# A change to a kernel

A Trainium2 kernel in raw Bass. Each change is traced through the code before it is run; then its result is given, and at the end why.

## The inputs

From the reference program:

~~~python
D_MODEL = 1024
BATCH = 1
SEQ = 256
DEPTH = 1
PLE_DIM = 256
D_FF = 2816
FFN_RES_WEIGHT = 0.5
NORM_EPS = 1e-6
Q_BLOCK = 128
MLA_HEADS = 8
MLA_NOPE = 64
MLA_ROPE = 32
MLA_QK = MLA_NOPE + MLA_ROPE
MLA_V = 64
Q_LORA = 384
KV_LORA = 256
ROPE_BASE = 10000.0
SB_HEADS = 8
SB_HEAD_DIM = 64
SB_WIDTH = SB_HEADS * SB_HEAD_DIM
MLA_WIDTH = MLA_HEADS * MLA_V
COL_CQ = Q_LORA
COL_CKV = KV_LORA
COL_KROPE = MLA_ROPE
COL_SB = 3 * SB_WIDTH
COL_GATES = 2 * D_MODEL
IN_COLS = COL_CQ + COL_CKV + COL_KROPE + COL_SB + COL_GATES
SPLITS = list(np.cumsum([COL_CQ, COL_CKV, COL_KROPE, COL_SB])[:])
CHUNK = 64
EPS = 1e-6
N_HEADS = 16
N_KV_HEADS = 4
HEAD_DIM = 64
ROPE_DIM = HEAD_DIM // 4
ROPE_THETA = 500000.0
IDX_HEADS = 8
IDX_DIM = 64
TOPK_MAX = 256
SSD_D_INNER = 2 * D_MODEL
SSD_HEAD_DIM = 64
SSD_HEADS = SSD_D_INNER // SSD_HEAD_DIM
SSD_GROUPS = 4
SSD_STATE = 128
SSD_CONV = 4
SSD_XBC = SSD_D_INNER + 2 * SSD_GROUPS * SSD_STATE
N_EXPERT_GROUPS = 4
EXPERTS_PER_GROUP = 8
def setup_inputs(seed=0):
    out = dict(first_inputs(seed))
    for name, value in second_inputs(seed + 1).items():
        if name != "x":
            out[name + "_2"] = value
    return out
def setup_inputs(seed=0):
    import zlib
    import numpy as np
    out = dict(_drawn_inputs(seed))
    spreads = {}
    factors = {'ffn1_norm': 2.852,
     'mix_norm': 2.894,
     'q_latent_norm': 5.7,
     'kv_latent_norm': 4.305,
     'q_head_norm': 6.384,
     'k_head_norm': 5.091,
     'ffn2_norm': 3.634,
     'ple_norm': 45.32,
     'q_norm_2': 41.453,
     'k_norm_2': 45.699,
     'idx_k_norm_2': 15.123,
     'conv_b_2': 3.037,
     'ssd_norm_2': 26.608,
     'b_route_group_2': 31.72,
     'b_route_expert_2': 32.536,
     'd_skip_2': 2.889,
     'ffn_norm_2': 8.0}
    for name, (base, spread) in spreads.items():
        noise = np.random.default_rng([zlib.crc32(name.encode()), seed]).standard_normal(out[name].shape)
        drawn = base * np.exp(spread * noise) if base else spread * noise
        out[name] = __import__('jax').numpy.asarray(drawn.astype(out[name].dtype))
    for name, factor in factors.items():
        out[name] = (out[name] * factor).astype(out[name].dtype)
    return out
~~~

## The kernel

This version passes the check below. Parts that the changes do not touch are left out, as marked.

~~~python
from contextlib import ExitStack
import numpy as np
import concourse.bass as bass
from concourse import mybir
ALU = mybir.AluOpType
ACT = mybir.ActivationFunctionType
F32 = mybir.dt.float32
F32R = mybir.dt.float32r
I32 = mybir.dt.int32
AX = mybir.AxisListType.X
P = 128
T = 256
NT = T // P
D = 1024
KD = D // P
# ... lines 16 to 26 left out
NX = (DI + 2 * SG * SN) // P
TAPS = 4
NE, EG, EPG, EH = 32, 4, 8, 256
# ... lines 30 to 45 left out
SLAB = 2048
# ... lines 47 to 78 left out
def two_blocks(nc, a, out):
    with ExitStack() as ctx:
        def sb(name, shape, dt=F32, scope=ctx):
            return scope.enter_context(nc.sbuf_tensor("sb_" + name, shape, dt))
        bank = [ctx.enter_context(nc.psum_tensor(f"bank{i}", [P, 512], F32)) for i in range(8)]
# ... lines 84 to 116 left out
        def S(name):
            sem = place.get(name, (name, 0))[0]
            if sem not in sems:
                sems[sem] = ctx.enter_context(nc.semaphore(sem))
            return sems[sem]
        def reach(name, count):
            base = place.get(name, (name, 0))[1]
            return S(name), count + base if base else count
# ... lines 125 to 127 left out
        X = sb("X", [P, NT, D])
        Uh = sb("Uh", [P, KD, T], F32R)
        Ul = sb("Ul", [P, KD, T], F32R)
        xn = sb("xn", [P, NT, D])
# ... lines 132 to 138 left out
        zero = sb("zero", [P, 512], F32R)
# ... lines 140 to 151 left out
        ident = const("ident")
        stat_at = {}
        def stat(name, n):
# ... lines 155 to 157 left out
            at, _ = stat_at[name]
# ... lines 159 to 170 left out
        def gcol(name, i):
            return G[:, gain_at[name] + i:gain_at[name] + i + 1]
# ... lines 173 to 231 left out
        with ExitStack() as p3:
            PICK = sb("PICK", [P, NT, EG + 1, P], F32R, p3)
            PICKT = sb("PICKT", [P, EG + 1, T], F32R, p3)
            SUh = sb("SUh", [P, KD, EG, P], F32R, p3)
            SUl = sb("SUl", [P, KD, EG, P], F32R, p3)
# ... lines 237 to 240 left out
            XNh = sb("XNh", [P, NT, D], F32R, p3)
# ... lines 242 to 245 left out
        XNl = Ul[:].rearrange("p (t c) n -> p t (c n)", t=NT)
# ... lines 247 to 251 left out
        slab_of, slabs, loops = {}, [], {}
# ... lines 253 to 321 left out
        def part_cols(i):
            kc, ncol = slabs[i][1:] if i not in range_of_loops else (2, SLAB // 2)
            return [slice(lo * ncol, hi * ncol) for lo, hi in parts(kc)]
        def load(sp, i, q=None, src=None):
# ... lines 326 to 333 left out
            kc, ncol = (src.shape[1], src.shape[2]) if src is not None else slabs[i][1:]
            src = slabs[i][0] if src is None else src
            for h, (lo, hi) in enumerate(parts(kc)):
                if i >= NSLOT or q is not None:
                    n = h + 1 if part_cols(i) == part_cols(i - NSLOT) else 2
                    sp.wait_ge(*reach("lo_done", 2 * (i - NSLOT) + n + (0 if q is None else q * 6)))
                dst = raw[:, i % NSLOT, lo * ncol:hi * ncol].rearrange("p (k n) -> p k n", n=ncol)
                sp.dma_start(dst, src[:, lo:hi]).then_inc(S(f"raw_full{i % NSLOT}{h}"), 16)
        def split_hi(i, q=None):
            off = 0 if q is None else q
            for h, c in enumerate(part_cols(i)):
                if h == 0 and (i >= NSLOT or q is not None):
                    nc.scalar.wait_ge(*reach("slab_used", i - NSLOT + 1 + 3 * off))
# ... lines 347 to 349 left out
                nc.scalar.activation(whi[:, i % NSLOT, c], raw[:, i % NSLOT, c], ACT.Copy).then_inc(S("hi_done"), 1)
        def split_lo(i, q=None):
            off = 0 if q is None else q
            for h, c in enumerate(part_cols(i)):
                nc.vector.wait_ge(*reach("hi_done", 2 * i + h + 1 + 6 * off))
                nc.vector.tensor_tensor(wlo[:, i % NSLOT, c], raw[:, i % NSLOT, c], whi[:, i % NSLOT, c].bitcast(F32),
                                        ALU.subtract).then_inc(S("lo_done"), 1)
# ... lines 357 to 367 left out
        def used(eng, name, k=0):
            eng.wait_ge(*reach("slab_used", slab_of[name] + k + 1))
        pe, act, dve, pool = nc.tensor, nc.scalar, nc.vector, nc.gpsimd
        owner = [None] * 8
        def claim(b, sem, count):
            if owner[b] is not None:
                pe.wait_ge(*reach(owner[b][0], owner[b][1]))
            owner[b] = (sem, count)
        def mm3(o, lh, ll, rh, rl, start, stop):
            pe.matmul(o, lh, rh, start=start, stop=False, skip_group_check=True)
            pe.matmul(o, lh, rl, start=False, stop=False, skip_group_check=True)
            return pe.matmul(o, ll, rh, start=False, stop=stop, skip_group_check=True)
        def wslab(i, kc, ncol):
            sl = i % NSLOT
            v = lambda w: w[:, sl, 0:kc * ncol].rearrange("p (k n) -> p k n", n=ncol)
            return v(whi), v(wlo)
        fresh = []
        def chunk_order(kc, outs, xh):
            if fresh and xh is fresh[0][2]:
                stage, step, _ = fresh.pop()
                for k in range(kc):
                    pe.wait_ge(*reach(stage, k // step + 1))
                    for n in outs:
                        yield k, n
            else:
                for n in outs:
                    for k in range(kc):
                        yield k, n
        def by_feature(i, b, xh, xl, kc, ncol, k0=0, n0=0, n1=None, start=True, stop=True):
            wh, wl = wslab(i, kc, ncol)
            n1 = ncol // P if n1 is None else n1
            for k, n in chunk_order(kc, range(n0, n1), xh):
                f = slice(n * P, (n + 1) * P)
# ... lines 401 to 410 stand in the diff
            return last
        def need(name):
            pe.wait_ge(*reach("lo_done", 2 * slab_of[name] + 2))
            return slab_of[name]
        def act_norm(nm, ready, gain):
            for t in range(NT):
                act.wait_ge(*reach(ready[0], ready[1 + t]))
                act.activation(xn[:, t], X[:, t], ACT.Square, accum_out=stat("norm", 4)[:, t:t + 1]).then_inc(S(nm + "_ss"), 1)
            for j in range(KD // 2):
                act.wait_ge(*reach(nm + "_tr", j + 1))
                for c in range(2):
                    act.activation(Uh[:, 2 * j + c], bank[4 + j][:, c * T:(c + 1) * T], ACT.Copy,
                                   scale=gcol(gain, 2 * j + c)).then_inc(S(nm + "_hi"), 1)
# ... lines 424 to 435 left out
        def dve_norm(nm, gain):
            for t in range(NT):
                dve.wait_ge(*reach(nm + "_r", t + 1))
                dve.tensor_scalar(xn[:, t], X[:, t], stat("norm", 4)[:, 2 + t:3 + t], None, ALU.mult).then_inc(S(nm + "_xn"), 1)
            for j in range(KD // 2):
                dve.wait_ge(*reach(nm + "_hi", 2 * j + 2))
                for c in range(2):
                    dve.scalar_tensor_tensor(Ul[:, 2 * j + c], bank[4 + j][:, c * T:(c + 1) * T], gcol(gain, 2 * j + c),
                                             Uh[:, 2 * j + c].bitcast(F32), ALU.mult, ALU.subtract).then_inc(S(nm + "_lo"), 1)
# ... lines 445 to 456 left out
        def pe_ffn(nm, n):
# ... lines 458 to 463 left out
            def up(i, g, q=None):
                off = 0 if q is None else 3 * q
                for j, done in enumerate(("_silu", "_mul")):
# ... lines 467 to 469 left out
                    by_feature(g + j, 4 + j, Uh, Ul, KD, 256).then_inc(S("slab_used"), 1)
            def down(i, g, q=None, last=False):
                hh_, hl_ = (hh, hl) if not last else (hh_last, hl_last)
                pe.wait_ge(*reach("lo_done", 2 * (g + 1 + (0 if q is None else 3 * q))))
# ... lines 474 to 483 left out
                m.then_inc(S("slab_used"), 1)
# ... lines 485 to 491 left out
        def act_ffn(nm, n):
            b = slab_of[nm]
            def silu(i, used_by):
                act.wait_ge(*reach("slab_used", used_by))
# ... lines 496 to 509 left out
        def dve_ffn(nm, n):
            b = slab_of[nm]
            def mul(i, used_by):
                dve.wait_ge(*reach("slab_used", used_by))
# ... lines 514 to 528 left out
            for t in range(NT):
                for half in range(2):
                    if 2 * t + half < 3:
                        dve.wait_ge(*reach(nm + "_acc", 2 * t + half + 1))
                    else:
                        dve.wait_ge(*reach("slab_used", b + 3 * n))
# ... lines 535 to 537 left out
        def pool_ffn(nm, n):
            b = slab_of[nm]
            def hidden(i, first=False, last=False):
                hh_, hl_ = (hh, hl) if not last else (hh_last, hl_last)
                pool.wait_ge(*reach(nm + "_mul", i + 1))
                if not first and not last:
                    pool.wait_ge(*reach("slab_used", i * 3 + b + 2))
                pool.tensor_tensor(hh_[:, :], sgh[:, 1], zero[:, :].bitcast(F32), ALU.add).then_inc(S(nm + "_hh"), 1)
                pool.wait_ge(*reach(nm + "_hh", i + 1))
                pool.tensor_tensor(hl_[:, :], sgh[:, 1], hh_[:, :].bitcast(F32), ALU.subtract).then_inc(S(nm + "_h"), 1)
            hidden(0, True)
            with pool.Fori(1, n - 1) as i:
                hidden(i)
            hidden(n - 1, False, True)
        def runs(eng, body, n):
            for g in range(n // EPG):
                end = g == n // EPG - 1
                body(g * EPG, g, 0)
                body(g * EPG + 1, g, 1)
                with eng.Fori(2, EPG - end) as e:
# ... lines 558 to 564 stand in the diff
                    last = pe.transpose(bank[3][:, c * P:(c + 1) * P], sgh[:, 1, c * P:(c + 1) * P], ident)
# ... lines 566 to 572 stand in the diff
                wh, wl = wslab(i, 2, D)
                for half in range(2):
                    c = slice(half * 512, (half + 1) * 512)
                    for k in range(2):
                        f = slice(k * P, (k + 1) * P)
                        m = mm3(bank[6 + half][:, :], hh[:, f], hl[:, f], wh[:, k, c], wl[:, k, c], first and k == 0, k == 1)
                m.then_inc(S("slab_used"), 1)
            def put_back(s, parts):
                for n_, part in enumerate(parts):
                    t, half = divmod(part, 2)
                    if n_ == 0 and part == 0:
                        pe.wait_ge(*reach("y_lo", 2 * s + 2))
                    if part < 3:
                        if s:
                            pe.wait_ge(*reach("put_ev", 4 * s - 3 + (3, 1, 2)[part]))
                    else:
                        pe.wait_ge(*reach("put_ev", 4 * s + 1))
                    c, tk = slice(half * 512, (half + 1) * 512), slice(t * P, (t + 1) * P)
                    u = slot_set(s)
                    pe.matmul(bank[part % 3][:, :], PICKT[:, u, tk], Yh[:, c], start=True, stop=False, skip_group_check=True)
                    pe.matmul(bank[part % 3][:, :], PICKT[:, u, tk], Yl[:, c], start=False, stop=True,
                              skip_group_check=True).then_inc(S("put"), 1)
            def body(E, g, kind):
# ... lines 596 to 603 stand in the diff
                project(1, b, E, u)
                again = kind == 1 and g > 0
                if again:
                    put_back(g - 1 + s0, (0, 1, 2))
                down(b + 1, E, kind == 1)
                if again:
                    put_back(g - 1 + s0, (3,))
                if kind == 3:
                    turn(E + 1)
                    down(b - 1, E + 1, False)
                    put_back(g + s0, (0, 1, 2, 3))
            runs(pe, body, n)
        def act_experts(b, n, e0, s0):
            def copy_out(s):
                for half in range(2):
                    if s:
                        act.wait_ge(*reach("put", 4 * s))
                    act.activation(Yh[:, half * 512:(half + 1) * 512], bank[6 + half][:, :], ACT.Copy).then_inc(S("y_hi"), 1)
            def copy_put(s):
                for part in range(4):
# ... lines 624 to 626 left out
                    act.activation(PUT[:, part], bank[part % 3][:, :], ACT.Copy).then_inc(S("put_ev"), 1)
            def body(E, g, kind):
                first = isinstance(E, int) and E == 0
                if first:
                    act.wait_ge(*reach("slab_used", b + 1))
                else:
                    act.wait_ge(*reach("slab_used", b + 3 * E))
                if not first or e0:
                    act.wait_ge(*reach("moe_mul", E + e0))
# ... lines 636 to 642 left out
                if kind == 0 and not first:
                    act.wait_ge(*reach("slab_used", b + 3 * E + 2))
# ... lines 645 to 647 left out
                act.wait_ge(*reach("moe_t", E + e0 + 1))
                act.activation(hh[:, 0:T], bank[3][:, 0:T], ACT.Copy).then_inc(S("moe_hh"), 1)
                if more:
                    split_hi(b + 4, E)
                else:
                    act.wait_ge(*reach("slab_used", b + 3 * n))
# ... lines 654 to 656 left out
        def dve_experts(b, n, e0, s0):
            def low_out(s):
                for half in range(2):
                    dve.wait_ge(*reach("y_hi", 2 * s + half + 1))
                    c = slice(half * 512, (half + 1) * 512)
                    dve.tensor_tensor(Yl[:, c], bank[6 + half][:, :], Yh[:, c].bitcast(F32), ALU.subtract).then_inc(S("y_lo"), 1)
            def body(E, g, kind):
                first = isinstance(E, int) and E == 0
                dve.wait_ge(*reach("slab_used", (b + 2) if first else b + 1 + 3 * E))
                dve.wait_ge(*reach("moe_silu", E + e0 + 1))
# ... lines 667 to 677 left out
                dve.wait_ge(*reach("moe_hh", E + e0 + 1))
                dve.tensor_tensor(hl[:, 0:T], bank[3][:, 0:T], hh[:, 0:T].bitcast(F32), ALU.subtract).then_inc(S("moe_h"), 1)
# ... lines 680 to 719 left out
        def dve_rope(nm, buf, H, lo, half, cos, sin):
# ... lines 721 to 728 left out
            dve.tensor_tensor(x1, m[0], m[1], ALU.subtract).then_inc(S(nm + "_turn"), 1)
            dve.tensor_tensor(x2, m[2], m[3], ALU.add).then_inc(S(nm + "_turn"), 1)
        def pe_attention(nm, H, qt, kt, v):
            for i in range(-1, H + 3):
                if i + 1 < H:
# ... lines 734 to 737 left out
                    pe.matmul(b[:, P:3 * P], qt(n)[:, P:T], kt(n), start=False, stop=True,
                              skip_group_check=True).then_inc(S(nm + "_s"), 1)
# ... lines 740 to 746 left out
                if i >= 3:
# ... lines 748 to 754 left out
                    pe.matmul(o[:, P:T], v(h, 1), aw[:, 3 + h % 2, T:3 * P], start=False, stop=True,
                              skip_group_check=True).then_inc(S(nm + "_av"), 1)
        def dve_attention(nm, H, bias, scale, outh, outl):
            mx, nmx, sm, rs = (stat(f"att_{k}", 32) for k in range(4))
            for i in range(H + 5):
                if i < H:
# ... lines 761 to 763 left out
                    for t, (lo, hi) in enumerate(((0, P), (P, 3 * P))):
                        dve.tensor_tensor_reduce(out=aw[:, i % 3, lo:hi], in0=bank[i % 3][:, lo:hi], in1=bias[:, lo:hi],
                                                 scale=1.0, scalar=-3e38, op0=ALU.add, op1=ALU.max,
                                                 accum_out=mx[:, 2 * i + t:2 * i + t + 1]).then_inc(S(nm + "_mx"), 1)
                    dve.wait_ge(*reach(nm + "_mx", 2 * i + 2))
                    dve.tensor_scalar(nmx[:, 2 * i:2 * i + 2], mx[:, 2 * i:2 * i + 2], -scale, None,
# ... lines 770 to 779 left out
                if h >= 0 and h % 2 == 1:
                    dve.wait_ge(*reach(nm + "_ohi", h // 2 + 1))
                    dve.tensor_tensor(outl[:, h // 2], bank[5 + (h // 2) % 2][:, 0:T], outh[:, h // 2].bitcast(F32),
                                      ALU.subtract).then_inc(S(nm + "_olo"), 1)
        def act_attention(nm, H, scale, outh):
            nmx, sm = stat("att_1", 32), stat("att_2", 32)
            for i in range(H + 5):
                if i < H:
                    act.wait_ge(*reach(nm + "_nm", i + 1))
                    for t, (lo, hi) in enumerate(((0, P), (P, 3 * P))):
                        act.activation(aw[:, i % 3, lo:hi], aw[:, i % 3, lo:hi], ACT.Exp, bias=nmx[:, 2 * i + t:2 * i + t + 1],
                                       scale=scale, accum_out=sm[:, 2 * i + t:2 * i + t + 1]).then_inc(S(nm + "_exp"), 1)
                if 2 <= i < H + 2:
                    h = i - 2
                    act.wait_ge(*reach(nm + "_pt", h + 1))
                    if h >= 2:
                        act.wait_ge(*reach(nm + "_av", h - 1))
                    act.activation(aw[:, 3 + h % 2, :], bank[3 + h % 2][:, 0:3 * P], ACT.Copy).then_inc(S(nm + "_ptc"), 1)
                h = i - 4
                if h >= 0 and h % 2 == 1:
                    act.wait_ge(*reach(nm + "_av", h + 1))
                    act.activation(outh[:, h // 2], bank[5 + (h // 2) % 2][:, 0:T], ACT.Copy).then_inc(S(nm + "_ohi"), 1)
        gate2_bank = (7, 4, 7, 0, None, None, 6, 7)
        def xbc_bank(j):
            return (2, 3, 5, 6)[j] if j < 4 else 7
        awf = aw[:, :].rearrange("p a n -> p (a n)")
        def EM(n):
            return awf[:, n % 4 * 512:(n % 4 + 1) * 512]
        rt_at = {}
        def rt(name, n):
            if name not in rt_at:
                rt_at[name] = sum(v[1] for v in rt_at.values()), n
            at, _ = rt_at[name]
            assert at + n <= 3 * 384
            return awf[:, at:at + n]
        def overflow(eng):
            return nc.values_load(OV[0:1, 0:1], engines=[eng.engine], min_val=0, max_val=1,
                                  skip_runtime_bounds_check_because="VectorE writes 0 or 1")
        def first_expert(eng):
            return nc.values_load(OV[0:1, 1:2], engines=[eng.engine], min_val=0, max_val=NE - EPG,
# ... lines 820 to 833 left out
        def _(sp):
# ... lines 835 to 857 left out
        def _(_e):
# ... lines 859 to 864 left out
            for t in range(NT):
                act.wait_ge(*reach(f"ld_x{t}", 16))
                act.activation(xn[:, t], X[:, t], ACT.Square, accum_out=stat("norm", 4)[:, t:t + 1]).then_inc(S("n1_ss"), 1)
            act.wait_ge(*reach("gains", 2))
            for j in range(KD // 2):
                act.wait_ge(*reach("n1_tr", j + 1))
                for c in range(2):
                    act.activation(Uh[:, 2 * j + c], bank[4 + j][:, c * T:(c + 1) * T], ACT.Copy,
                                   scale=gcol("ffn1_norm", 2 * j + c)).then_inc(S("n1_hi"), 1)
# ... lines 874 to 897 left out
            for j, (nm, dst) in enumerate((("sq", sqT), ("sk", skT))):
                for i in range(2):
                    hi_upto(f"{nm}{i}")
                    used(act, f"{nm}{i}")
                    act.activation(dst[:, 2 * i:2 * i + 2].rearrange("p c n -> p (c n)"), bank[3 + 2 * j + i][:, :], ACT.Copy,
                                   scale=0.125 if nm == "sq" else 1.0).then_inc(S("sqk_ev"), 1)
# ... lines 904 to 1025 left out
            def conv_first(j):
                act.wait_ge(*reach("xb_ev", 3 * j + 1))
                for c in range(2):
                    ch = 2 * j + c
                    act.activation(XC[:, ch], sgh[:, j % 2, c * T:(c + 1) * T], ACT.Identity, bias=gcol("conv_b_2", ch),
                                   scale=gcol("conv_w_2", (TAPS - 1) * NX + ch)).then_inc(S("xb_ev"), 1)
# ... lines 1032 to 1053 left out
            for i in range(H2 + 5):
                if i < H2:
                    act.wait_ge(*reach("dsa_nm", i + 1))
                    for t, (lo, hi) in enumerate(((0, P), (P, 3 * P))):
                        act.activation(aw[:, i % 3, lo:hi], aw[:, i % 3, lo:hi], ACT.Exp, bias=nmx[:, 2 * i + t:2 * i + t + 1],
                                       scale=HD ** -0.5, accum_out=sm[:, 2 * i + t:2 * i + t + 1]).then_inc(S("dsa_exp"), 1)
# ... lines 1060 to 1088 left out
            for j in range(8):
                act.wait_ge(*reach("xs_tr", j + 1))
                act.activation(XS[:, :, j * 256:(j + 1) * 256], tok(j % 4, 256), ACT.Copy).then_inc(S("xs_ev"), 1)
            act.wait_ge(*reach("bt_tr", 1))
            act.activation(BTM[:].rearrange("p g n -> p (g n)"), bank[4][:, :], ACT.Copy).then_inc(S("bt_ev"), 1)
            act.wait_ge(*reach("acs", 2))
            act.activation(ssm[:, 7], ssm[:, 7], ACT.Exp).then_inc(S("ee"), 1)
            act.activation(ssm[:, 9], ssm[:, 5], ACT.Exp).then_inc(S("ee"), 1)
            def side_out(u):
# ... lines 1098 to 1101 left out
                act.activation(dst.rearrange("p c n -> p (c n)"), bank[7][:, :], ACT.Copy).then_inc(S("side_ev"), 1)
            for u in range(8):
                if u < 6:
                    hi_upto(f"wa{u}" if u < 4 else f"g{u}")
                for k in range(2):
                    n = 2 * u + k
                    act.wait_ge(*reach("seg", n + 1))
                    act.activation(EM(n), EM(n), ACT.Exp).then_inc(S("seg_e"), 1)
                if u < 4:
                    act.wait_ge(*reach("st_mm", u + 1))
                    act.activation(ST[:, u], bank[6][:, :], ACT.Copy).then_inc(S("st_ev"), 1)
# ... lines 1113 to 1131 left out
            for j in range(8):
                act.wait_ge(*reach("yt_tr", j + 1))
                for c in range(2):
                    act.activation(YTh[:, 2 * j + c], bank[j % 4][:, c * T:(c + 1) * T], ACT.Copy,
                                   scale=gcol("ssd_norm_2", 2 * j + c)).then_inc(S("yt_hi"), 1)
# ... lines 1137 to 1142 left out
                act.activation(v, v, ACT.Sigmoid).then_inc(S("g2sig"), 1)
            for q in range(4):
                hi_upto(f"ws{q}1")
                act.wait_ge(*reach("m2_s", q + 1))
                act.activation(Uh[:, 2 * q:2 * q + 2].rearrange("p c n -> p (c n)"), sgh[:, q % 2], ACT.Copy).then_inc(S("m2_hi"), 1)
            hi_upto("wo3")
            act_norm("n6", ("x5", 4, 4), "ffn_norm_2")
            for t in range(NT):
                act.activation(XNh[:, t], xn[:, t], ACT.Copy).then_inc(S("xn_hi"), 1)
            hi_upto("router")
# ... lines 1153 to 1164 stand in the diff
                act.activation(PICKT[:, 2 * j:2 * j + m].rearrange("p g n -> p (g n)"), bank[(0, 1, 3)[j]][:, 0:m * T],
                               ACT.Copy).then_inc(S("pt_ev"), 1)
            act.wait_ge(*reach("cw_mm", 1))
            act.activation(CW[:].rearrange("p e o -> p (e o)"), bank[2][:, 0:(EG + 1) * EPG], ACT.Copy).then_inc(S("cw_ev"), 1)
            act.preload_act_table(ACT.Silu)
            act_experts(slab_of["moe"], NE, 0, 0)
            act.wait_ge(*reach("over", 1))
            flag = overflow(act)
            with act.If(flag != 0):
                for c in range(KD):
                    act.wait_ge(*reach("su_mm", KD + c // 4 + 1))
                    act.activation(SUh[:, c, 0], bank[4 + c // 4][:, c % 4 * P:(c % 4 + 1) * P], ACT.Copy,
                                   scale=gcol("ffn_norm_2", c)).then_inc(S("su_hi"), 1)
                split_hi(over)
                split_hi(over + 1)
                act_experts(over, EPG, NE, EG)
        @block.vector
        def _(_e):
            dve.memset(zero[:, :].bitcast(F32), 0.0).then_inc(S("zeroed"), 1)
# ... lines 1184 to 1205 left out
            c1 = 6.28125
            c2 = float(np.float32(np.floor((2 * np.pi - c1) * 2 ** 17) / 2 ** 17))
            c3 = float(np.float32(2 * np.pi - c1 - c2))
            src = ang
            for n, part in enumerate((c1, c2, c3)):
                dst = (rope1[:, 2], rope1[:, 3], r)[n]
                link(dve.scalar_tensor_tensor(dst, k, -part, src, ALU.mult, ALU.add))
                src = dst
# ... lines 1214 to 1228 left out
            for c in range(5):
                dve.wait_ge(*reach("lt_hi", min(5, c // 2 * 2 + 2)))
                gain = gcol("q_latent_norm", c) if c < 3 else gcol("kv_latent_norm", c - 3)
                dve.scalar_tensor_tensor(Ll[:, c], bank[1 + c // 2][:, c % 2 * T:(c % 2 + 1) * T], gain, Lh[:, c].bitcast(F32),
                                         ALU.mult, ALU.subtract).then_inc(S("lt_lo"), 1)
# ... lines 1234 to 1383 left out
            for i in range(H2 + 5):
                if i < H2:
# ... lines 1386 to 1388 left out
                    for t, (lo, hi) in enumerate(((0, P), (P, 3 * P))):
                        dve.tensor_tensor_reduce(out=aw[:, i % 3, lo:hi], in0=bank[i % 3][:, lo:hi], in1=SELB[:, lo:hi],
                                                 scale=1.0, scalar=-3e38, op0=ALU.add, op1=ALU.max,
# ... lines 1392 to 1478 left out
            for j in range(8):
                dve.wait_ge(*reach("yt_hi", 2 * j + 2))
                for c in range(2):
                    dve.scalar_tensor_tensor(YTl[:, 2 * j + c], bank[j % 4][:, c * T:(c + 1) * T], gcol("ssd_norm_2", 2 * j + c),
                                             YTh[:, 2 * j + c].bitcast(F32), ALU.mult, ALU.subtract).then_inc(S("yt_lo"), 1)
            for q in range(4):
# ... lines 1485 to 1494 left out
                dve.tensor_tensor(Ul[:, u].rearrange("p c n -> p (c n)"), sgh[:, q % 2], Uh[:, u].rearrange("p c n -> p (c n)").bitcast(F32),
                                  ALU.subtract).then_inc(S("m2_lo"), 1)
            for i in range(4):
# ... lines 1498 to 1500 left out
                dve.tensor_tensor(xs_, xs_, bank[i].rearrange("p (t n) -> p t n", t=NT), ALU.add).then_inc(S("x5"), 1)
            dve.wait_ge(*reach("x5", 4))
# ... lines 1503 to 1506 left out
            def rlink(ins):
                n_r[0] += 1
                ins.then_inc(S("route"), 1)
                dve.wait_ge(*reach("route", n_r[0]))
            tk = lambda at, n: bank[0].rearrange("p (t n) -> p t n", t=NT)[:, :, at:at + n]
            bc = lambda v, axis, shape: v.unsqueeze(axis).to_broadcast(shape)
            gl, el = rt("gl", 8).rearrange("p (t g) -> p t g", t=NT), rt("el", 64).rearrange("p (t n) -> p t n", t=NT)
            rlink(dve.tensor_tensor(gl, tk(0, EG), bc(pb("b_route_group_2"), 1, [P, NT, EG]), ALU.add))
            rlink(dve.tensor_tensor(el, tk(EG, NE), bc(pb("b_route_expert_2"), 1, [P, NT, NE]), ALU.add))
            gmax, gexp = rt("gmax", 2), rt("gexp", 8).rearrange("p (t g) -> p t g", t=NT)
            rlink(dve.tensor_reduce(gmax, gl, AX, ALU.max))
            dve.tensor_tensor(gexp, gl, bc(gmax, 2, [P, NT, EG]), ALU.subtract).then_inc(S("r_gl"), 1)
            def ranks(nm, v, n):
                a_, b_ = (rt(nm + x, NT * n * n).rearrange("p (t i j) -> p t i j", t=NT, i=n) for x in "ab")
                vj, vi = bc(v, 2, [P, NT, n, n]), bc(v, 3, [P, NT, n, n])
                before = const("before").rearrange("p (i j) -> p i j", i=EPG)[:, 0:n, 0:n]
                dve.tensor_tensor(a_, vj, vi, ALU.is_gt).then_inc(S("route"), 1)
                n_r[0] += 1
                rlink(dve.tensor_tensor(b_, vj, vi, ALU.is_equal))
                for t in range(NT):
                    dve.tensor_tensor(b_[:, t], b_[:, t], before, ALU.mult).then_inc(S("route"), 1)
                    n_r[0] += 1
                dve.wait_ge(*reach("route", n_r[0]))
                rlink(dve.tensor_tensor(a_, a_, b_, ALU.add))
                r_ = rt(nm + "r", NT * n).rearrange("p (t i) -> p t i", t=NT)
                rlink(dve.tensor_reduce(r_, a_, AX, ALU.add))
                return r_
            gr = ranks("g", gl, EG)
# ... lines 1535 to 1543 stand in the diff
            rlink(dve.scalar_tensor_tensor(key, rt("oh", 8), -FAR, ahead, ALU.mult, ALU.add))
            for t in range(NT):
# ... lines 1546 to 1551 stand in the diff
            for t in range(NT):
                dve.tensor_scalar(PICK[:, t, EG], const("slot"), rt("rank", NT)[:, t:t + 1], None, ALU.is_equal).then_inc(S("pick"), 1)
            big, ov = rt("big", 2 * EG), rt("ov", 2)
            rlink(dve.tensor_scalar(big[:, 0:EG], bank[2][:, NT * EG:(NT + 1) * EG], float(P), None, ALU.is_gt))
# ... lines 1556 to 1575 stand in the diff
            rlink(dve.tensor_scalar(den[:, 2:4], rt("d", 2), 1.0, None, ALU.add))
            rlink(dve.reciprocal(den, den))
            w01 = rt("w01", 4)
            rlink(dve.tensor_tensor(w01[:, 0:2], den[:, 0:2], den[:, 2:4], ALU.mult))
            rlink(dve.tensor_tensor(w01[:, 2:4], w01[:, 0:2], rt("d", 2), ALU.mult))
# ... lines 1581 to 1591 stand in the diff
            with dve.If(flag != 0):
                for c in range(KD):
                    dve.wait_ge(*reach("su_hi", KD + c // 4 * 4 + 4))
                    dve.scalar_tensor_tensor(SUl[:, c, 0], bank[4 + c // 4][:, c % 4 * P:(c % 4 + 1) * P], gcol("ffn_norm_2", c),
                                             SUh[:, c, 0].bitcast(F32), ALU.mult, ALU.subtract).then_inc(S("su_lo"), 1)
                split_lo(over)
                split_lo(over + 1)
                dve_experts(over, EPG, NE, EG)
        @block.gpsimd
        def _(_e):
            pool.memset(halves, -0.5).then_inc(S("halves"), 1)
# ... lines 1603 to 1617 left out
                pool.tensor_tensor(aw[:, 2 + i % 2], aw[:, 2 + i % 2], const("earlier"), ALU.mult).then_inc(S("sb_spm"), 1)
# ... lines 1619 to 1653 left out
        def _(_e):
            pe.wait_ge(*reach("ld_ident", 16))
            pe.wait_ge(*reach("ld_rows", 16 * (len(gain_rows) + 1)))
            for j, (rows, nr) in enumerate(((rows1, n_rows1), (rows2, n_rows2))):
                claim(j, "gains", j + 1)
                pe.transpose(bank[j][:, 0:nr], rows[0:nr, :], ident[0:nr, 0:nr]).then_inc(S("rows_tr"), 1)
# ... lines 1660 to 1664 left out
            for i in range(3):
                s_ = need(f"lat{i}")
                claim(i, "lat_ev", i + 1)
                by_token(s_, i, Uh, Ul, KD, slabs[s_][2]).then_inc(S("slab_used"), 1)
# ... lines 1669 to 1717 left out
            for i in range(8 + 4):
                if i < 8:
# ... lines 1720 to 1722 left out
                    pe.matmul(bank[i % 4][:, T:3 * P], skT[rows, c, P:T], sqT[rows, c, P:T], start=False, stop=True,
                              skip_group_check=True).then_inc(S("sb_z"), 1)
                h = i - 2
                if 0 <= h < 8:
# ... lines 1727 to 1730 left out
                    pe.matmul(b[:, T:3 * P], const("neg_from"), sp_[:, T:3 * P], start=False, stop=True,
                              skip_group_check=True).then_inc(S("sb_t"), 1)
# ... lines 1733 to 1829 left out
            for i in range(-1, H2 + 3):
# ... lines 1831 to 1843 left out
                if i >= 3:
# ... lines 1845 to 1851 left out
                    pe.matmul(o[:, P:T], V2[:, 1, f], aw[:, 3 + h % 2, T:3 * P], start=False, stop=True,
                              skip_group_check=True).then_inc(S("dsa_av"), 1)
# ... lines 1854 to 1862 left out
            pe.matmul(bank[5][:, 2 * SH:3 * SH], const("ones"), ssm[:, 2], start=False, stop=True,
                      skip_group_check=True).then_inc(S("acs_mm"), 1)
# ... lines 1865 to 1883 left out
            for u in range(9):
                if u < 8:
                    t, g = divmod(u, 4)
                    for k in range(2):
                        n = 2 * u + k
                        claim(n % 4, "seg", n + 1)
                        for h in range(4):
                            col = ssm[:, 2 + t, 8 * g + 4 * k + h:8 * g + 4 * k + h + 1].to_broadcast([P, P])
                            last = pe.matmul(bank[n % 4][:, h * P:(h + 1) * P], col, const("upto"), start=h == 0, stop=True,
                                             skip_group_check=True)
                        last.then_inc(S("seg_mm"), 1)
                    if t == 0:
# ... lines 1896 to 1898 left out
                        pe.matmul(bank[6][:, :], BTM[:, g], Xe[:], start=True, stop=True, skip_group_check=True).then_inc(S("st_mm"), 1)
                    if u < 6:
# ... lines 1901 to 1903 left out
                        src = (OAh, OAl) if u < 4 else (Uh, Ul)
                        by_feature(s_, 7, *src, KD, 256).then_inc(S("slab_used"), 1)
                if u >= 1:
# ... lines 1907 to 1915 left out
                    for h in range(8):
                        last = pe.matmul(bank[4 + v % 2][:, h * SP:(h + 1) * SP], EM(2 * v + h // 4)[:, h % 4 * P:(h % 4 + 1) * P],
                                         Xd[:, v % 2, h * SP:(h + 1) * SP], start=h == 0, stop=True, skip_group_check=True)
                    last.then_inc(S("y_mm"), 1)
            for c in range(8):
                s_ = need(f"z{c}")
                claim(c % 4, "z_s", c + 1)
                by_token(s_, c % 4, Uh, Ul, KD, 256).then_inc(S("slab_used"), 1)
            for g in (6, 7):
                s_ = need(f"g{g}")
                claim(gate2_bank[g], "g2_ev", g - 1)
                by_feature(s_, gate2_bank[g], Uh, Ul, KD, 256).then_inc(S("slab_used"), 1)
            for j in range(8):
                claim(j % 4, "yt_lo", 2 * j + 2)
                for c in range(2):
                    ch = 2 * j + c
                    for t in range(NT):
                        pe.wait_ge(*reach("yn", 2 * (ch // 4) + t + 1))
                        last = pe.transpose(bank[j % 4][:, c * T + t * P:c * T + (t + 1) * P], XS[:, t, ch * P:(ch + 1) * P], ident)
                last.then_inc(S("yt_tr"), 1)
            fresh.append(("yt_lo", 1, YTh))
            for q in range(4):
                claim(4 + q, "m2_b", q + 1)
                for k in range(2):
                    if q == 0 and k == 1:
                        pe.wait_ge(*reach("yt_lo", 16))
                    s_ = need(f"ws{q}{k}")
                    by_feature(s_, 4 + q, YTh, YTl, KD, 256, k0=KD * k, start=k == 0, stop=k == 1).then_inc(S("slab_used"), 1)
            fresh.append(("m2_lo", 2, Uh))
            for i in range(4):
# ... lines 1946 to 1955 stand in the diff
            ahead = const("earlier", 0, P)
            for n, (cols, w_, t) in enumerate(((0, ahead, 0), (1, const("ones"), 0), (1, ahead, 1), (2, const("ones"), 0),
# ... lines 1958 to 1963 stand in the diff
                claim(4 + c % 4, "su_lo", c + 1)
                for t in range(NT):
                    for k, x_ in enumerate((XNh, XNl)):
# ... lines 1967 to 1990 stand in the diff
                    for t in range(NT):
                        for k, x_ in enumerate((XNh, XNl)):
                            last = pe.matmul(bank[4 + c // 4][:, c % 4 * P:(c % 4 + 1) * P], x_[:, t, c * P:(c + 1) * P], PICK[:, t, EG],
                                             start=c % 4 + t + k == 0, stop=t + k == 2, skip_group_check=True)
                    if c % 4 == 3:
                        last.then_inc(S("su_mm"), 1)
                pe.wait_ge(*reach("su_lo", 2 * KD))
                pe_experts(over, EPG, NE, EG, lambda s: s)
_INS = ["x", "p", "positions", "ffn1_norm", "ffn1_w_in", "ffn1_w_out", "mix_norm", "w_in", "q_latent_norm", "w_q_up",
        "kv_latent_norm", "w_kv_up", "q_head_norm", "k_head_norm", "w_branch_mla", "w_branch_sb", "w_out", "ffn2_norm",
        "ffn2_w_in", "ffn2_w_out", "ple_norm", "w_ple_gate", "w_ple_proj", "attn_norm_2", "w_in_2", "q_norm_2",
        "k_norm_2", "idx_k_norm_2", "conv_w_2", "conv_b_2", "dt_bias_2", "a_log_2", "d_skip_2", "ssd_norm_2",
        "w_attn_branch_2", "w_ssd_branch_2", "w_out_2", "ffn_norm_2", "w_route_group_2", "b_route_group_2",
# ... lines 2004 to 2018 left out
~~~

## The check

Each version is built for the chip and then run in the instruction-level simulator with its race detector on. The run must end, and the outputs must be finite and agree with the reference within bounds. A version can fail by a data race, a semaphore race, a deadlock, NaN or inf, wrong values, a read of memory that it has not written, or a refusal by the build. The simulator fills memory that was never written with NaN and refuses most reads of bytes that still belong to an earlier tile.

## Change 1, to the kernel above

~~~diff
--- before.py
+++ after.py
@@ -401,10 +401,10 @@
                 last = mm3(bank[b][:, (n - n0) * T:(n - n0 + 1) * T], wh[:, k, f], wl[:, k, f], xh[:, k0 + k], xl[:, k0 + k],
                            start and n == n0 and k == 0, stop and k == kc - 1)
             return last
-        def by_token(i, b, xh, xl, kc, ncol, k0=0, c0=0, c1=None, tiles=range(NT), step=256, start=True):
+        def by_token(i, b, xh, xl, kc, ncol, k0=0, c0=0, c1=None, tiles=range(NT), step=256, start=True, src=None):
             wh, wl = wslab(i, kc, ncol)
             c1 = ncol if c1 is None else c1
-            for k, n in chunk_order(kc, range(len(tiles)), xh):
+            for k, n in chunk_order(kc, range(len(tiles)), xh if src is None else src):
                 tk = slice(tiles[n] * P, (tiles[n] + 1) * P)
                 last = mm3(bank[b][:, n * step:n * step + c1 - c0], xh[:, k0 + k, tk], xl[:, k0 + k, tk], wh[:, k, c0:c1],
                            wl[:, k, c0:c1], start and n == 0 and k == 0, k == kc - 1)
@@ -558,7 +558,7 @@
                     body(g * EPG + e, g, 2)
                 if end:
                     body(n - 1, g, 3)
-        def pe_experts(b, n, e0, s0, slot_set):
+        def pe_experts(b, n, e0, s0, slot_set, behind_first=None):
             def turn(E):
                 pe.wait_ge(*reach("moe_mul", E + e0))
                 for c in range(2):
@@ -566,7 +566,7 @@
                 last.then_inc(S("moe_t"), 1)
             def project(j, i, E, u):
                 pe.wait_ge(*reach("lo_done", 2 * (i + 1) + 6 * E))
-                by_token(i, 4 + j, SUh[:, :, u], SUl[:, :, u], KD, 256, tiles=[0]).then_inc(S("slab_used"), 1)
+                by_token(i, 4 + j, SUh[:, :, u], SUl[:, :, u], KD, 256, tiles=[0], src=SUh).then_inc(S("slab_used"), 1)
             def down(i, E, first):
                 pe.wait_ge(*reach("moe_h", E + e0))
                 pe.wait_ge(*reach("lo_done", 2 * (i + 1) + 6 * E))
@@ -596,8 +596,12 @@
                 first = isinstance(E, int) and E == 0
                 u = g if n > EPG else 0
                 if first:
+                    if behind_first is not None:
+                        fresh.append(("su_lo", 1, SUh))
                     project(0, b, 0, u)
                     project(1, b + 1, 0, u)
+                    if behind_first is not None:
+                        behind_first()
                     return
                 turn(E)
                 project(0, b - 1, E, u)
@@ -1153,12 +1157,12 @@
             act.preload_act_table(ACT.Exp)
             act.wait_ge(*reach("r_gl", 1))
             act.activation(rt("gexp", 8), rt("gexp", 8), ACT.Exp).then_inc(S("r_e"), 1)
-            act.wait_ge(*reach("r_d", 1))
-            act.activation(rt("d", 2), rt("d", 2), ACT.Exp).then_inc(S("r_e"), 1)
             for c in range(KD):
                 act.wait_ge(*reach("su_mm", c + 1))
                 act.activation(SUh[:, c].rearrange("p g n -> p (g n)"), bank[4 + c % 4][:, :], ACT.Copy,
                                scale=gcol("ffn_norm_2", c)).then_inc(S("su_hi"), 1)
+            act.wait_ge(*reach("r_d", 1))
+            act.activation(rt("d", 2), rt("d", 2), ACT.Exp).then_inc(S("r_e"), 1)
             for j in range(3):
                 act.wait_ge(*reach("pt_mm", j + 1))
                 m = min(2, EG + 1 - 2 * j)
@@ -1535,9 +1539,8 @@
             oh = rt("oh", 8).rearrange("p (t g) -> p t g", t=NT)
             dve.tensor_scalar(oh, gr, 0.0, None, ALU.is_equal).then_inc(S("oh"), 1)
             dve.wait_ge(*reach("oh", 1))
-            for t in range(NT):
-                dve.wait_ge(*reach("xn_hi", t + 1))
-                dve.tensor_tensor(XNl[:, t], xn[:, t], XNh[:, t].bitcast(F32), ALU.subtract).then_inc(S("xn_lo"), 1)
+            dve.wait_ge(*reach("xn_hi", 1))
+            dve.tensor_tensor(XNl[:, 0], xn[:, 0], XNh[:, 0].bitcast(F32), ALU.subtract).then_inc(S("xn_lo"), 1)
             dve.wait_ge(*reach("rank_mm", 1))
             ahead = bank[2][:, 0:NT * EG]
             key, mine = rt("key", NT * EG), rt("mine", NT * EG)
@@ -1546,6 +1549,27 @@
                 for g in range(EG):
                     dve.tensor_scalar(PICK[:, t, g], const("slot"), key[:, EG * t + g:EG * t + g + 1], None,
                                       ALU.is_equal).then_inc(S("pick"), 1)
+            dve.wait_ge(*reach("xn_hi", 2))
+            dve.tensor_tensor(XNl[:, 1], xn[:, 1], XNh[:, 1].bitcast(F32), ALU.subtract).then_inc(S("xn_lo"), 1)
+            e4 = rt("e4", 64).rearrange("p (t g e) -> p t g e", t=NT, g=EG)
+            rlink(dve.tensor_tensor(e4, el.rearrange("p t (g e) -> p t g e", g=EG), bc(oh, 3, [P, NT, EG, EPG]), ALU.mult))
+            ein = rt("ein", 16).rearrange("p (t e) -> p t e", t=NT)
+            rlink(dve.tensor_reduce(ein, e4.rearrange("p t g e -> p t e g"), AX, ALU.add))
+            er = ranks("e", ein, EPG)
+            for c in range(KD):
+                dve.wait_ge(*reach("su_hi", c + 1))
+                dve.scalar_tensor_tensor(SUl[:, c].rearrange("p g n -> p (g n)"), bank[4 + c % 4][:, :], gcol("ffn_norm_2", c),
+                                         SUh[:, c].rearrange("p g n -> p (g n)").bitcast(F32), ALU.mult,
+                                         ALU.subtract).then_inc(S("su_lo"), 1)
+            v01, picks = rt("v01", 4), []
+            for k in range(2):
+                pk = rt(f"pick{k}", 16).rearrange("p (t e) -> p t e", t=NT)
+                rlink(dve.tensor_scalar(pk, er, float(k), None, ALU.is_equal))
+                pe_ = rt(f"pv{k}", 16).rearrange("p (t e) -> p t e", t=NT)
+                rlink(dve.tensor_tensor(pe_, pk, ein, ALU.mult))
+                rlink(dve.tensor_reduce(v01[:, 2 * k:2 * k + 2], pe_, AX, ALU.add))
+                picks.append(pk)
+            dve.tensor_tensor(rt("d", 2), v01[:, 2:4], v01[:, 0:2], ALU.subtract).then_inc(S("r_d"), 1)
             rlink(dve.tensor_tensor(mine, rt("oh", 8), ahead, ALU.mult))
             rlink(dve.tensor_reduce(rt("rank", NT), mine.rearrange("p (t g) -> p t g", t=NT), AX, ALU.add))
             rlink(dve.tensor_scalar(rt("rank", NT), rt("rank", NT), -FAR - P, None, ALU.add))
@@ -1556,20 +1580,6 @@
             rlink(dve.tensor_tensor(big[:, EG:], big[:, 0:EG], const("group_base"), ALU.mult))
             rlink(dve.tensor_reduce(ov, big.rearrange("p (a g) -> p a g", a=2), AX, ALU.add))
             dve.tensor_copy(OV[:], ov).then_inc(S("over"), 1)
-            e4 = rt("e4", 64).rearrange("p (t g e) -> p t g e", t=NT, g=EG)
-            rlink(dve.tensor_tensor(e4, el.rearrange("p t (g e) -> p t g e", g=EG), bc(oh, 3, [P, NT, EG, EPG]), ALU.mult))
-            ein = rt("ein", 16).rearrange("p (t e) -> p t e", t=NT)
-            rlink(dve.tensor_reduce(ein, e4.rearrange("p t g e -> p t e g"), AX, ALU.add))
-            er = ranks("e", ein, EPG)
-            v01, picks = rt("v01", 4), []
-            for k in range(2):
-                pk = rt(f"pick{k}", 16).rearrange("p (t e) -> p t e", t=NT)
-                rlink(dve.tensor_scalar(pk, er, float(k), None, ALU.is_equal))
-                pe_ = rt(f"pv{k}", 16).rearrange("p (t e) -> p t e", t=NT)
-                rlink(dve.tensor_tensor(pe_, pk, ein, ALU.mult))
-                rlink(dve.tensor_reduce(v01[:, 2 * k:2 * k + 2], pe_, AX, ALU.add))
-                picks.append(pk)
-            dve.tensor_tensor(rt("d", 2), v01[:, 2:4], v01[:, 0:2], ALU.subtract).then_inc(S("r_d"), 1)
             dve.wait_ge(*reach("r_e", 2))
             den = rt("den", 4)
             rlink(dve.tensor_reduce(den[:, 0:2], gexp, AX, ALU.add))
@@ -1581,11 +1591,6 @@
             for k in range(2):
                 rlink(dve.tensor_tensor(picks[k], picks[k], bc(w01[:, 2 * k:2 * k + 2], 2, [P, NT, EPG]), ALU.mult))
             dve.tensor_tensor(picks[0], picks[0], picks[1], ALU.add).then_inc(S("cw"), 1)
-            for c in range(KD):
-                dve.wait_ge(*reach("su_hi", c + 1))
-                dve.scalar_tensor_tensor(SUl[:, c].rearrange("p g n -> p (g n)"), bank[4 + c % 4][:, :], gcol("ffn_norm_2", c),
-                                         SUh[:, c].rearrange("p g n -> p (g n)").bitcast(F32), ALU.mult,
-                                         ALU.subtract).then_inc(S("su_lo"), 1)
             dve.wait_ge(*reach("cw_ev", 1))
             dve_experts(slab_of["moe"], NE, 0, 0)
             flag = overflow(dve)
@@ -1946,10 +1951,18 @@
                 s_ = need(f"wo{i}")
                 claim(i, "x5", i + 1)
                 by_token(s_, i, Uh, Ul, KD, 256).then_inc(S("slab_used"), 1)
+            def idle_turns(n, b):
+                for _ in range(n):
+                    pe.matmul(bank[b][:, :], zero[:, 0:P], zero[:, :], start=True, stop=True, skip_group_check=True)
+            pe.wait_ge(*reach("x5", 2))
+            idle_turns(10, 1)
             pe_norm("n6")
+            idle_turns(3, 1)
             s_ = need("router")
             claim(0, "oh", 1)
             by_token(s_, 0, Uh, Ul, KD, EG + NE).then_inc(S("slab_used"), 1)
+            pe.wait_ge(*reach("x5", 4))
+            idle_turns(7, 1)
             pe.wait_ge(*reach("oh", 1))
             claim(2, "over", 1)
             oh = [rt("oh", 8)[:, EG * t:EG * (t + 1)] for t in range(NT)]
@@ -1958,6 +1971,7 @@
                                                (2, const("ones"), 1))):
                 last = pe.matmul(bank[2][:, cols * EG:(cols + 1) * EG], w_, oh[t], start=n == 0, stop=True, skip_group_check=True)
             last.then_inc(S("rank_mm"), 1)
+            idle_turns(10, 1)
             pe.wait_ge(*reach("pick", NT * EG))
             pe.wait_ge(*reach("xn_lo", NT))
             for c in range(KD):
@@ -1967,24 +1981,22 @@
                         last = pe.matmul(bank[4 + c % 4][:, :], x_[:, t, c * P:(c + 1) * P], PICK[:, t, 0:EG].rearrange("p g n -> p (g n)"),
                                          start=t + k == 0, stop=t + k == 2, skip_group_check=True)
                 last.then_inc(S("su_mm"), 1)
-            pe.wait_ge(*reach("pick", NT * (EG + 1)))
-            for j in range(3):
-                claim((0, 1, 3)[j], "pt_ev", j + 1)
-                for g in range(2 * j, min(EG + 1, 2 * j + 2)):
+            def weights_and_places():
+                pe.wait_ge(*reach("pick", NT * (EG + 1)))
+                for j in range(3):
+                    claim((0, 1, 3)[j], "pt_ev", j + 1)
+                    for g in range(2 * j, min(EG + 1, 2 * j + 2)):
+                        for t in range(NT):
+                            last = pe.transpose(bank[(0, 1, 3)[j]][:, (g - 2 * j) * T + t * P:(g - 2 * j) * T + (t + 1) * P], PICK[:, t, g].bitcast(F32), ident)
+                    last.then_inc(S("pt_mm"), 1)
+                pe.wait_ge(*reach("cw", 1))
+                claim(2, "cw_ev", 1)
+                for g in range(EG + 1):
                     for t in range(NT):
-                        last = pe.transpose(bank[(0, 1, 3)[j]][:, (g - 2 * j) * T + t * P:(g - 2 * j) * T + (t + 1) * P], PICK[:, t, g].bitcast(F32), ident)
-                last.then_inc(S("pt_mm"), 1)
-            pe.wait_ge(*reach("cw", 1))
-            claim(2, "cw_ev", 1)
-            for g in range(EG + 1):
-                for t in range(NT):
-                    last = pe.matmul(bank[2][:, g * EPG:(g + 1) * EPG], PICK[:, t, g].bitcast(F32), rt("pick0", 16)[:, t * EPG:(t + 1) * EPG],
-                                     start=g == 0 and t == 0, stop=t == 1, skip_group_check=True)
-            last.then_inc(S("cw_mm"), 1)
-            pe.wait_ge(*reach("su_lo", KD))
-            pe.wait_ge(*reach("pt_ev", 3))
-            pe.wait_ge(*reach("cw_ev", 1))
-            pe_experts(slab_of["moe"], NE, 0, 0, lambda s: s)
+                        last = pe.matmul(bank[2][:, g * EPG:(g + 1) * EPG], PICK[:, t, g].bitcast(F32), rt("pick0", 16)[:, t * EPG:(t + 1) * EPG],
+                                         start=g == 0 and t == 0, stop=t == 1, skip_group_check=True)
+                last.then_inc(S("cw_mm"), 1)
+            pe_experts(slab_of["moe"], NE, 0, 0, lambda s: s, weights_and_places)
             flag = overflow(pe)
             with pe.If(flag != 0):
                 for c in range(KD):
~~~

### Trace

1. The hunks in order.
- `by_token` gains `src`, which is passed to `chunk_order` in place of `xh`.
- `pe_experts` gains `behind_first`. `project` passes `src=SUh`.
- The expert `body` for E = 0 appends `("su_lo", 1, SUh)` to `fresh`, projects into banks 4 and 5, then calls `behind_first()`.
- ScalarE: the second `r_e` Exp moves behind the eight `su_hi` copies.
- VectorE: `XNl[:, 1]` moves behind the PICK writes. The e4, ein, ranks and `r_d` block moves up, and the `su_lo` loop now stands inside it, before `r_d`.
- VectorE: the old copies of those blocks are removed.
- TensorE: `idle_turns` writes zeros into bank 1 in four places.
- TensorE: the pt and cw blocks become `weights_and_places`, and the waits on `su_lo` KD, `pt_ev` 3 and `cw_ev` 1 before `pe_experts` go.

2. Does `fresh` match? `fresh and xh is fresh[0][2]` is now tested with `SUh` itself, the object appended. The earlier entry `("m2_lo", 2, Uh)` is popped by the first `wo0` product, whose `xh` is `Uh`. For project(0) the list therefore yields k = 0..7 with `su_lo` waits 1, 2, ..., 8, provided `pe_norm`'s left-out lines leave nothing in the list that the router product does not pop. Project(1) finds the list empty and runs with no further wait, after project(0) has already met `su_lo` 8.

3. `idle_turns` on bank 1. `pe.wait_ge(*reach("x5", 2))` follows VectorE's add that reads bank[1] (i = 1, the second `x5`). The routing reads banks 0 and 2, and the norm uses 4 to 7. The next user of bank 1 is the j = 1 transpose, on TensorE itself. `zero` is memset first thing on VectorE, long before `x5`. Operand widths are 128 stationary and 512 moving columns, one 2 KiB bank. No conflict appears here.

4. Can the new order lock? TensorE's su products need `pick` 8, `xn_lo` 2 and, from c = 4, `su_lo` c-3.
- VectorE issues `xn_lo` 1, the eight picks and `xn_lo` 2 with no wait on su products before them.
- ScalarE's `su_hi` loop now precedes its wait on `r_d`, and VectorE emits `r_d` only after its `su_lo` loop. That order agrees.
- `cw` follows `r_e` 2, which follows `r_d`; TensorE waits for `cw` after both projects.
- `pick` 10 and `over` come from VectorE before `cw`, with no wait on `pt_mm`.
No cycle.

5. The removed `pt_ev` and `cw_ev` waits. PICKT is read in `put_back`, which for part 0 waits for `y_lo`. VectorE makes that after `y_hi`, and ScalarE issues it after its `pt_ev` copies. Bank 3 is rewritten in `turn`, behind `moe_mul`, which VectorE issues behind `moe_silu`, on ScalarE after the `pt_ev` and `cw_ev` copies. VectorE itself still has `dve.wait_ge(*reach("cw_ev", 1))`. These are closed by those chains.

6. The removed `su_lo` KD wait. Besides the data in SUh and SUl, which chunk waits now cover, it also guarded the banks. The su loop writes `bank[4 + c % 4]`: c = 0 and c = 4 both go to bank 4, c = 1 and 5 to bank 5, 2 and 6 to bank 6, 3 and 7 to bank 7. Project(0) writes bank 4 + 0 = bank 4, columns 0 to 255. Is bank 4's second use, c = 4, read out before project(0)'s first matmul?

7. Running the waits by hand. `claim(4 + c % 4, "su_lo", c + 1)` waits for the previous owner:
- c = 4 waits `su_lo` 1, c = 5 waits 2, c = 6 waits 3, c = 7 waits 4.
- So after c = 7 is issued, TensorE has seen `su_lo` at least 4.
- `project(0, b, 0, u)` then waits `lo_done` 2*(b+1), and `chunk_order` at k = 0 waits `su_lo` 1, already true.
- The first `mm3` with `start and n == 0 and k == 0` writes bank 4.

The c = 4 content of bank 4 is read by ScalarE's copy into `SUh[:, 4]` (behind `su_mm` 5) and by VectorE's `scalar_tensor_tensor` for `SUl[:, 4]`, whose completion is `su_lo` 5. TensorE waits for 5 only at k = 4. The writes of k = 0..3, twelve matmuls, go into bank 4 ordered after `su_lo` 4 only.

8. Might another wait close that? `project` has no `claim`, and neither has `by_token` or the printed E = 0 lines of `body`. The remaining candidate is `lo_done` for slab b, if VectorE split that slab only after its `su_lo` loop. The lines from that loop to `dve_experts` are the v01, rank, big, den, w01 and picks lines, with no `split_lo`. `dve_experts`' own first act is to wait for `slab_used` b + 2, which needs both projects. So the slab's low half must come from before this stretch, and `lo_done` gives no ordering with `su_lo` 5. TensorE's own c = 5..7 products order nothing on the readers either.

9. Effect. VectorE finishes c = 3 (`su_lo` 4), then waits `su_hi` 5 and reads bank 4. TensorE, released by `su_lo` 4, has only four c = 7 products before project(0). VectorE's c = 4 read of 512 columns can easily run at the same time as, or after, project(0)'s k = 0 write. The Trainium skill's PSUM page says two engines on the same bank and quadrant at once raise a collision, and the hardware neither arbitrates nor stalls. Even without overlap, nothing orders the read before the overwrite.

10. Project(1) into bank 5: project(0) ended past `su_lo` 8, and c = 5 is done at `su_lo` 6. This one is safe. XNl aliases Ul, whose router product VectorE has already consumed through bank 0. The moved `rt` names keep disjoint columns, since each new name is laid after all earlier ones.

11. Weighing: locks, `fresh` matching, the idle products and the moved waits all close. The fault left is that bank 4's c = 4 tile is still being read, with only `su_lo` 4 ordered before project(0)'s write where `su_lo` 5 would be needed. It stands on every schedule as an unordered pair, so the forecast is a data race on PSUM bank 4 flagged by the detector, ahead of any wrong values in SUl or SUh chunk 4.

Verdict before the run: it fails with a data race (chance of passing: 5 in 100).

### Result

The version failed with a data race.

~~~text
PsumBankConflict: PSUM bank conflict (core 0): PE WRITE(bank4) and the earlier Activation READ(bank4) both use PSUM bank 4, partitions 0-31, and nothing orders them: the earlier instruction is Activation instruction #769 and engine PE is only synchronized with Activation instructions through #768.
Prior Instruction I-2178 : ACT Activation wait:S[su_mm]>=5 out=[dt.float32r@sb_SUh_set+2048:[[4096, 128], [1, 512]]] in=[dt.float32@bank4_set:[[512, 128], [1, 512]], 0, dt.float32@sb_G_set+49:[[256, 128], [1, 1]], 0] func=ActivationFunctionType.Copy  update:S[su_hi]++1
Current Instruction I-11605 :  PE Matmult wait:S[su_lo]>=1 out=[dt.float32@bank4_set:[[512, 128], [1, 256]]] in=[dt.float32r@sb_whi_set:[[6144, 128], [1, 256]], dt.float32r@sb_SUh_set:[[4096, 128], [1, 128]]] start_tensor_calc=True stop_tensor_calc=False tile_size=(128, 128) tile_position=(0, 0) 
~~~

## Trying a fix

Steps 6, 7 and 9 found this: PE's Matmult, released at `su_lo` 1, overwrites bank 4, while Activation #769, waiting for `su_mm` 5, reads it; PE is synchronized only through #768. One repair is to supply `su_lo` 5 before `project(0)`; bank 5 is covered already.

~~~diff
--- before.py
+++ after.py
@@ -598,4 +598,5 @@
                 if first:
                     if behind_first is not None:
+                        pe.wait_ge(*reach("su_lo", KD // 2 + 1))
                         fresh.append(("su_lo", 1, SUh))
                     project(0, b, 0, u)
~~~

`KD // 2 + 1` is 5. VectorE reaches `su_lo` 5 after its own read of bank 4, itself behind `su_hi` 5, so both readers are ordered before the write. All eight su products are already issued, so the wait cannot lock. Chunk waits 6 to 8 remain. The risk is a second fault, hidden so far, in the moved blocks after this point; the traced chains there close, so passing is likely. Chance of passing: 90 in 100.

The patched version passed the check.

`su_lo` 1 is only the wait on the failing matmul itself: TensorE had already met `su_lo` 4 in the `claim` for c = 7. The message reports a missing order, not an overlap in time that was seen. The run confirms that `su_lo` 5 before `project(0)` satisfies the check, with no second fault showing; the patched version was not run on a chip. It cures the fault and keeps change 1. It gives up the k = 0 to 3 products of `project(0)` starting before chunk 4 is read out. A `claim` of bank 4 there would wait for the same count. Chunk waits 1 to 5 now add nothing.

## Why change 1 failed

The rule that decides the case is the check's: two engines may use the same partitions of one PSUM bank, as here partitions 0-31 of bank 4, only when something orders them. The Trainium skill's PSUM page says overlapping access to one bank and quadrant raises `PSUM_COLLISION` with no arbitration, so on a chip an overlap can raise that error and return wrong data. Before change 1, `pe.wait_ge(*reach("su_lo", KD))` protected these lines.

The trace in hindsight. The forecast was right; steps 6 and 7 decided it.

Step 2 has a false phrase: project(1) "runs with no further wait". `project` first waits on `lo_done` 2*(b+2); only the chunk waits are absent.

Step 9 tells the overlap through VectorE's read; the message names the ScalarE copy, which step 7 had listed too. Step 5 rests partly on left-out lines between `moe_silu` and `moe_mul`. The message bears step 8 out: `lo_done` gave no order past #768. In the patched version the order comes from `su_lo` 5.

To carry over. When a full wait on a loop's counter is replaced by per-chunk waits, check each PSUM bank that the consumer overwrites as well as its inputs: every read of what the bank held must be ordered before the first write, by a count or by another chain. Here `su_lo` 5 before k = 0 covers both the ScalarE and the VectorE read.
